# A change to a kernel

A Trainium2 kernel in raw Bass. Each change is traced through the code before it is run; then its result is given, and at the end why.

## The inputs

From the reference program:

~~~python
D_MODEL = 1024
BATCH = 1
SEQ = 512
DEPTH = 1
DEC_BATCH = 8
DEC_SEQ = 4
PAST_LEN = 256
PAGE_SIZE = 128
PLE_DIM = 256
D_FF = 2816
GLA_HEADS = 4
GLA_DK = 64
GLA_DV = 128
GLA_RANK = 16
GLA_GATE_TEMP = 16.0
GLA_CHUNK = 64
SB_HEADS = 8
SB_DH = 64
SB_QBLOCK = 128
SB_BIAS_INIT = -8.0
EPS = 1e-6
GLA_QK_W = GLA_HEADS * GLA_DK
GLA_V_W = GLA_HEADS * GLA_DV
SB_W = SB_HEADS * SB_DH
MIX_WIDTH = GLA_V_W + SB_W
IN_SIZES = (GLA_QK_W, GLA_QK_W, GLA_V_W, GLA_V_W, GLA_RANK, SB_W, SB_W, SB_W)
IN_WIDTH = 2 * GLA_QK_W + 2 * GLA_V_W + GLA_RANK + 3 * SB_W
kernel_name = 'hymba_gla_stickbreak_macaron_decoder_step'
_drawn_inputs = setup_inputs
def setup_inputs(seed: int = 0) -> dict:
    key = jax.random.key(seed)
    ks = jax.random.split(key, 40)
    n_pages = PAST_LEN // PAGE_SIZE
    used = DEC_BATCH * n_pages
    n_pool = used + used // 4
    def nrm(k, shape, scale=1.0):
        return jax.random.normal(k, shape, jnp.float32) * scale
    def gain(k, n):
        return 1.0 + nrm(k, (DEPTH, n), 0.05)
    page_table = jax.random.permutation(ks[0], n_pool)[:used].reshape(DEC_BATCH, n_pages).astype(jnp.int32)
    return {
        'x_prompt': nrm(ks[1], (BATCH, SEQ, D_MODEL)),
        'x_sample': nrm(ks[2], (DEC_BATCH, DEC_SEQ, D_MODEL)),
        'cache_sb_k': nrm(ks[3], (DEPTH, n_pool, PAGE_SIZE, SB_HEADS, SB_DH)),
        'cache_sb_v': nrm(ks[4], (DEPTH, n_pool, PAGE_SIZE, SB_HEADS, SB_DH)),
        'state_gla': nrm(ks[5], (DEPTH, DEC_BATCH, GLA_HEADS, GLA_DK, GLA_DV)),
        'page_table': page_table,
        'p_prompt': nrm(ks[6], (DEPTH, BATCH, SEQ, PLE_DIM)),
        'p_sample': nrm(ks[7], (DEPTH, DEC_BATCH, DEC_SEQ, PLE_DIM)),
        'f1_pre': gain(ks[8], D_MODEL),
        'f1_in': nrm(ks[9], (DEPTH, D_MODEL, 2 * D_FF), D_MODEL ** -0.5),
        'f1_out': nrm(ks[10], (DEPTH, D_FF, D_MODEL), D_FF ** -0.5),
        'f1_post': gain(ks[11], D_MODEL),
        'mix_pre': gain(ks[12], D_MODEL),
        'w_in': nrm(ks[13], (DEPTH, D_MODEL, IN_WIDTH), D_MODEL ** -0.5),
        'gate_w': nrm(ks[14], (DEPTH, GLA_RANK, GLA_QK_W), GLA_RANK ** -0.5),
        'gate_b': nrm(ks[15], (DEPTH, GLA_QK_W), 0.1),
        'gla_norm': gain(ks[16], GLA_DV),
        'sb_norm': gain(ks[17], SB_DH),
        'sb_bias': SB_BIAS_INIT + nrm(ks[28], (DEPTH, SB_HEADS), 0.1),
        'w_out': nrm(ks[18], (DEPTH, MIX_WIDTH, D_MODEL), MIX_WIDTH ** -0.5),
        'mix_post': gain(ks[19], D_MODEL),
        'f2_pre': gain(ks[20], D_MODEL),
        'f2_in': nrm(ks[21], (DEPTH, D_MODEL, 2 * D_FF), D_MODEL ** -0.5),
        'f2_out': nrm(ks[22], (DEPTH, D_FF, D_MODEL), D_FF ** -0.5),
        'f2_post': gain(ks[23], D_MODEL),
        'ple_pre': gain(ks[24], D_MODEL),
        'ple_w_gate': nrm(ks[25], (DEPTH, D_MODEL, D_MODEL), D_MODEL ** -0.5),
        'ple_w_up': nrm(ks[26], (DEPTH, PLE_DIM, D_MODEL), PLE_DIM ** -0.5),
        'ple_post': gain(ks[27], D_MODEL),
    }
def setup_inputs(seed=0):
    import zlib
    import numpy as np
    out = dict(_drawn_inputs(seed))
    spreads = {}
    factors = {'gla_norm': 3.476,
     'sb_bias': 8.0,
     'f2_pre': 2.957,
     'f2_post': 4.226,
     'ple_pre': 19.1,
     'ple_post': 3.482}
    for name, (base, spread) in spreads.items():
        noise = np.random.default_rng([zlib.crc32(name.encode()), seed]).standard_normal(out[name].shape)
        drawn = base * np.exp(spread * noise) if base else spread * noise
        out[name] = __import__('jax').numpy.asarray(drawn.astype(out[name].dtype))
    for name, factor in factors.items():
        out[name] = (out[name] * factor).astype(out[name].dtype)
    return out
~~~

## The kernel

This version passes the check below. Parts that the changes do not touch are left out, as marked.

~~~python
from contextlib import ExitStack
import concourse.bass as bass
from concourse import mybir
F32 = mybir.dt.float32
F32R = mybir.dt.float32r
I32 = mybir.dt.int32
U32 = mybir.dt.uint32
ALU = mybir.AluOpType
ACT = mybir.ActivationFunctionType
P = 128
D_MODEL = 1024
SEQ = 512
# ... lines 13 to 21 left out
GLA_HEADS, GLA_DK, GLA_DV, GLA_RANK = 4, 64, 128, 16
SB_HEADS, SB_DH = 8, 64
# ... lines 24 to 77 left out
def build(nc, a, o):
# ... lines 79 to 89 left out
    with ctx:
# ... lines 91 to 111 left out
        row_head = sb("row_head", [P, 4, SB_HEADS])
        head_mask = sb("head_mask", [P, SB_HEADS])
# ... lines 114 to 117 left out
        bias = sb("bias", [P, SB_HEADS])
# ... lines 119 to 133 left out
        extra = sb("extra", [P, 3 * 1280])
# ... lines 135 to 167 left out
        sb_z = [scratch(extra_flat, 0, [P, 1280]), raw[:, first_slot, 0:1280], scratch(spare[0], 0, [P, 1280]),
# ... lines 169 to 171 left out
        sb_s = [scratch(gone, 0, [P, 1280]), scratch(extra_flat, 1280, [P, 1280]), scratch(spare[1], 0, [P, 1280])]
# ... lines 173 to 181 left out
        Z_UNITS = [(0, 1, None), (0, 0, None), (0, 2, None), (1, 0, None), (1, 1, None), (1, 2, (0, 0)), (2, 0, None),
# ... lines 183 to 187 left out
        PAIR_READY = {p: n + 1 for n, (p, u, r) in enumerate(Z_UNITS) if u == 2}
# ... lines 189 to 235 left out
        names = """vec_in x_in0 x_in1 x_in2 x_in3 x_in4 x_in5 x_in6 x_in7 first_hi first_lo small_in first_in0 first_in1 first_in2 table_in page_in0 page_in1 page_in2 page_in3 page_in4 page_in5 page_in6 page_in7 vpage_in0 vpage_in1 vpage_in2 vpage_in3 vpage_in4 vpage_in5 vpage_in6 vpage_in7 vpage_in8 vpage_in9 vpage_in10 vpage_in11 vpage_in12 vpage_in13 vpage_in14 vpage_in15
# ... lines 237 to 241 left out
            z_full z_out z_masked abs_ready e_ready soft_log sp_ready c_full d_ready w_ready o_full o_out
# ... lines 243 to 246 left out
            og_full og_out wide_out on_full on_out sn_full sn_decayed sn_out
            gv_full gv_out so_out q_zero diag_half qz_ready k_stored v_stored nat_stored state_stored new_stored m_mid pg_ready pg_sig pg_out gg_ready m_sq m_norm m_ready sp_high_ready sp_low_ready sum_r_made nat_full nat_out ms_sq ms_sum ms_free ms_norm ms_ready half_full half_free y_half edge_sq pre_sq pre_add pre_ready pg_half""".split()
        sig = {n: sem(n) for n in names}
# ... lines 250 to 298 left out
        def _(sp):
# ... lines 300 to 323 left out
            def pages():
# ... lines 325 to 351 left out
                sp.wait_ge(sig["c_full"], 6)
# ... lines 353 to 397 left out
        def _(pe):
# ... lines 399 to 663 left out
            def outputs(p):
# ... lines 665 to 667 left out
                for hh in range(2):
# ... lines 669 to 675 left out
                    last.then_inc(sig["og_full"], 1)
            def z_unit(n):
# ... lines 678 to 681 left out
                elif n == 4:
                    pe.wait_ge(sig["og_out"], GLA_HEADS)
                    pe.wait_ge(sig["sn_out"], 8)
                else:
                    pe.wait_ge(sig["z_out"], n if n in (2, TURN) else n - 1)
# ... lines 687 to 728 left out
            for n in range(REST):
                if n == REST - 1:
                    z_unit(0)
                    z_unit(1)
                    pe.wait_ge(sig["z_out"], 1)
# ... lines 734 to 754 left out
            def natural(r):
                if r:
                    pe.wait_ge(sig["nat_out"], r)
                else:
                    pe.wait_ge(sig["og_out"], GLA_HEADS)
# ... lines 760 to 766 left out
            def prompt_sums(h):
# ... lines 768 to 785 left out
                both(PS[:, 6, 256:384], ones_r, 384, 128, stop=True).then_inc(sig["c_full"], 1)
            def prompt_out(p):
# ... lines 788 to 793 left out
                for j in range(4):
                    for wide in range(2 if j < 3 else 1):
                        for hh in range(2):
                            h = 2 * p + hh
                            out, w_ = PS[64 * hh:64 * hh + 64, 3], sb_z[h]
# ... lines 799 to 806 left out
            def head_sum(i):
# ... lines 808 to 813 left out
                elif i == 3:
                    pe.wait_ge(sig["d_ready"], SB_HEADS)
                elif i == 4:
                    pe.wait_ge(sig["d_ready"], SB_HEADS + 2)
# ... lines 818 to 826 left out
            def sample_z():
                pe.wait_ge(sig["setup_new"], 2)
                pe.wait_ge(sig["z_out"], TURN)
# ... lines 830 to 834 left out
            def sample_sums():
                pe.wait_ge(psum_free[T0["merge"] % 2], T0["merge"] // 2 + 1)
                pe.wait_ge(sig["sp_ready"], SB_HEADS + 2)
# ... lines 838 to 842 left out
                mm(PS[new, 1, 0:256], tri[new, new], s_new, start=True, stop=True).then_inc(sig["c_full"], 1)
# ... lines 844 to 848 left out
            for h in range(SB_HEADS):
# ... lines 850 to 869 left out
            pe.wait_ge(sig["w_ready"], SB_HEADS + 2)
# ... lines 871 to 905 left out
            pe.wait_ge(sig["o_out"], SB_HEADS // 2)
# ... lines 907 to 925 left out
        def _(act):
# ... lines 927 to 1032 left out
                return body
            def ffn(name, b, after):
                j = 2 * b + 1
                stage(f"{name}_down0", KD, down0)
                stage(f"{name}_up1", GROUPS[1], up(f"{name}_up1"))
                nc.scalar.preload_act_table_set("natural_log_exp_and_others")
                last = f"{name}_down1"
                stage(last, KD, down1(j), end=4)
                for c in range(4, KD):
                    t, quad, use = ticket(Step(c), last)
                    for nxt, c_ in edge_splits(last, after)[c]:
                        split_edge(nxt, c_, t)
                    if c < KD - 1:
                        down1(j)(Step(c), t, quad, use)
            nc.scalar.preload_act_table_set("natural_log_exp_and_others")
            act.dma_start(vec[:], a["vec"]).then_inc(sig["vec_in"], 16)
            for c0, c1, landed in FIRST:
                act.dma_start(raw[:, 0, c0:c1], a["f1_in"][0][:, c0:c1]).then_inc(landed, 16)
            act.wait_ge(sig["vec_in"], 16)
            for k in range(KD):
                act.wait_ge(sig[f"x_in{k}"], 16)
                c = VEC["f1_pre"] + k
                fn(a_hi[:, k, :], flat(x[:, k]), ACT.Copy, scale=vec[:, c:c + 1]).then_inc(sig["a_hi_ready"], 1)
                if k < 3:
                    c0, c1, landed = FIRST[k]
                    act.wait_ge(landed, 16)
                    fn(w_hi[:, 0, c0:c1], raw[:, 0, c0:c1], ACT.Copy).then_inc(sig["first_hi" if k < 2 else "split_hi"], 1)
                fn(flat(y[:, k]), flat(x[:, k]), ACT.Square).then_inc(sig["sq_ready"], 1)
            split(Step(0), "f1_up0", None)
            norm(0)
            nc.scalar.preload_act_table(ACT.Silu)
            up("f1_up0")(Step(0), *ticket(Step(0), "f1_up0"))
            stage("f1_up0", GROUPS[0], up("f1_up0"), first=1)
            ffn("f1", 0, [("in", 0), ("in", 1), ("in", 2), ("rest", 0)])
            edge(0, "mix_pre")
            norm(2, 1)
            def pair_decays(p):
                act.wait_ge(sig["cum_ready"], 2)
                fn(q_dec[p], cum[:, p, :], ACT.Exp, scale=1.0 / 16).then_inc(sig["eb_ready"], 1)
                fn(decay_last[:, p, 0:N_CH], cum[:, p, CH - 1:SEQ:CH], ACT.Exp, scale=1.0 / 16)
                fn(decay_last[:, p, N_CH:], cum[:, p, SEQ + DEC_SEQ - 1:T:DEC_SEQ], ACT.Exp,
                   scale=1.0 / 16).then_inc(sig["last_ready"], 1)
                act.wait_ge(sig["kl_diff"], p + 1)
                fn(kl, kl, ACT.Exp, scale=1.0 / 16).then_inc(sig["kl_exp"], 1)
            def level_exp(m):
                n_tok = T if (m - 1) % LEVELS < 2 else SEQ
                act.wait_ge(sig["lev_diff"], m)
                d_ = decay[m % 2][:, 0:n_tok]
                fn(d_, d_, ACT.Exp, scale=1.0 / 16).then_inc(sig["lev_exp"], 1)
            def outputs(p):
                act.wait_ge(sig["sn_decayed"], p + 1)
                for hh in range(2):
                    h = 2 * p + hh
                    act.wait_ge(sig["og_full"], h + 1)
                    fn(flat(y[:, h])[:, 0:SEQ], PS[:, 2 + hh, :], ACT.Copy).then_inc(sig["og_out"], 1)
            def keys_out(p):
                act.wait_ge(sig["klt_full"], p + 1)
                if p:
                    act.wait_ge(sig["u_full"], p)
                    act.wait_ge(sig["klb_ready"], p)
                fn(kl_nat, PS[:, 7, :].rearrange("p (c n) -> p c n", c=N_CH), ACT.Copy)
                fn(kl_new[:], PS[0:N_SAMPLE, 6, 64:64 + P], ACT.Copy).then_inc(sig["klt_out"], 1)
            act.wait_ge(sig["small_in"], 32)
            def logits(n):
                p, u, r = Z_UNITS[n]
                banks_ = unit_banks(n)
                act.wait_ge(sig["z_full"], n + 1)
                first, width = ((0, 512), (512, 384), (896, 384))[u]
                for hh in range(2):
                    h = 2 * p + hh
                    ins = fn(sb_z[h][:, first:first + width], PS[:, banks_[hh], 0:width], ACT.Identity,
                             bias=bias[:, h:h + 1], scale=SB_DH ** -0.5)
                if r is not None:
                    g, pg = r
                    c = 256 * pg + P * g
                    ins = fn(z_past[:, c:c + P], PS[:, banks_[0], 384:512], ACT.Copy)
                ins.then_inc(sig["z_out"], 1)
            def log_part(n, s_):
                act.wait_ge(sig["abs_ready"], n + 1)
                fn(s_, s_, ACT.Exp, scale=-1.0).then_inc(sig["e_ready"], 1)
# ... lines 1113 to 1122 stand in the diff
                    split(Step(n), "rest", T0["rest"] + n)
                if n == 1:
                    for p in range(2):
                        act.wait_ge(sig["la_abs"], p + 1)
                        fn(la_soft[p], la_soft[p], ACT.Exp, scale=-1.0).then_inc(sig["la_log"], 1)
                        act.wait_ge(sig["la_log"], 2 * p + 1)
                        fn(la_soft[p], la_soft[p], ACT.Ln, bias=1.0).then_inc(sig["la_log"], 1)
                elif n == 2:
                    pair_decays(0)
                    level_exp(1)
                elif 6 <= n <= 8:
                    r = n - 6
                    act.wait_ge(sig["gv_full"], r + 1)
                    if r < 2:
                        fn(gv_nat[:, 2 * r:2 * r + 2, :], PS[:, 6:8, :], ACT.Copy).then_inc(sig["gv_out"], 1)
                    else:
                        fn(gv_new, PS[0:N_SAMPLE, 6, :], ACT.Copy).then_inc(sig["gv_out"], 1)
                elif n in (9, 15):
                    keys_out(n // 15)
                elif n == 18:
                    for t in (T0["rest"] + 6, T0["rest"] + 7):
                        act.wait_ge(psum_free[t % 2], t // 2 + 1)
                    nc.scalar.preload_act_table(ACT.Silu)
                    fn(proj[:, GG:GG + 4], proj[:, GG:GG + 4], ACT.Silu).then_inc(sig["gg_ready"], 1)
                    nc.scalar.preload_act_table_set("natural_log_exp_and_others")
                elif n == 19:
                    outputs(0)
                    logits(0)
                    logits(1)
                    logits(2)
                if n in LEVEL_AFTER and n >= 3:
                    p, li = GLA_LEVELS[LEVEL_AFTER[n]]
                    if li and number(p, li) < 2 * LEVELS:
                        level_exp(number(p, li) + 1)
                if n == 9:
                    pair_decays(1)
            soft_part(0)
            outputs(1)
            soft_part(1)
            for n in range(3, Z_FIRST + 1):
                logits(n)
            def weight(n, w_):
                act.wait_ge(sig["d_ready"], n + 1)
                fn(w_, w_, ACT.Exp).then_inc(sig["w_ready"], 1)
            pairs = SB_HEADS // 2
            def head_square(i):
                if i >= 2:
                    full(act, T0["merge"] + i - 2)
                if i >= 4:
                    act.wait_ge(sig["o_out"], i - 3)
                n = T if i < 4 else SEQ
                fn(m_sq_buf[i % 2][:, 0:n], flat(y[:, i])[:, 0:n], ACT.Square).then_inc(sig["m_sq"], 1)
            def head_log(i):
                t = T0["merge"] + i
                full(act, t)
                if i >= 2:
                    act.wait_ge(sig["m_ready"], i - 1)
                if i < 4:
                    for half in range(2):
                        ins = fn(rstd[:, i % 2, half, :], PS[:, M_BANKS[i][half], 0:HALF], ACT.Ln, bias=eps[:],
                                 scale=1.0 / GLA_DV)
                else:
                    ins = fn(flat(rstd[:, i % 2])[:, 0:SEQ], PS[:, M_BANKS[i][0], :], ACT.Ln, bias=eps[:], scale=1.0 / SB_DH)
                ins.then_inc(psum_free[t % 2], 1)
            def head_root(i):
                t = T0["merge"] + i
                act.wait_ge(psum_free[t % 2], t // 2 + 1)
                r = flat(rstd[:, i % 2])[:, 0:T if i < 4 else SEQ]
                fn(r, r, ACT.Exp, scale=-0.5).then_inc(sig["m_norm"], 1)
            def head_high(i):
                act.wait_ge(sig["m_ready"], i + 1)
                if i == 0:
                    act.wait_ge(sig["n_out"], 2)
                elif i == 4:
                    act.wait_ge(sig["ms_ready"], 1)
                fn(a_hi[:, i, :], merged(i), ACT.Copy).then_inc(sig["a_hi_ready"], 1)
            for h in range(SB_HEADS):
                if h + 2 < SB_HEADS:
                    soft_part(h + 2)
                elif h == 6:
                    log_part(SB_HEADS, s_past)
                    log_part(SB_HEADS + 1, s_new)
# ... lines 1205 to 1207 left out
                weight(h, sb_z[h])
# ... lines 1209 to 1224 left out
            weight(SB_HEADS, w_past)
            weight(SB_HEADS + 1, w_new)
# ... lines 1227 to 1311 left out
        def _(dve):
# ... lines 1313 to 1549 left out
            def level_scores(g):
# ... lines 1551 to 1563 left out
                mask = level_mask[:, li - 1, :].bitcast(U32)
# ... lines 1565 to 1568 left out
            def new_keys(p):
                dve.wait_ge(sig["klt_out"], p + 1)
                if p:
                    dve.wait_ge(sig["sn_full"], 4 * p)
                v.tensor_tensor(kl_batch, kl_new[:].unsqueeze(1).broadcast_to([N_SAMPLE, DEC_BATCH, P]),
                                batch_mask[0:N_SAMPLE, :].unsqueeze(2).broadcast_to([N_SAMPLE, DEC_BATCH, P]),
                                ALU.mult).then_inc(sig["klb_ready"], 1)
            def chunk_states(p):
                dve.wait_ge(sig["u_full"], p + 1)
                dve.wait_ge(sig["last_ready"], p + 1)
                v.tensor_copy(state[p][:, 0, :], PS[:, 7, 0:P]).then_inc(sig["state_ready"], 1)
                for c in range(1, N_CH):
                    dve.wait_ge(sig["state_ready"], N_CH * p + c)
                    v.scalar_tensor_tensor(state[p][:, c, :], state[p][:, c - 1, :], decay_last[:, p, c:c + 1],
                                           PS[:, 7, c * P:(c + 1) * P], ALU.mult, ALU.add).then_inc(sig["state_ready"], 1)
            def sample_states(p, part):
                dve.wait_ge(sig["sn_full"], 4 * p + part + 1)
                dve.wait_ge(sig["sn_decayed"], p + 1)
                for hh in range(2):
                    r = slice(64 * hh, 64 * hh + 64)
                    src = PS[r, 7, :].rearrange("p (b h v) -> p b h v", b=2, h=2)[:, :, hh, :]
                    st_ = state_new[p][r, 2 * part:2 * part + 2, :]
                    ins = v.tensor_tensor(st_, src, st_, ALU.add)
                ins.then_inc(sig["sn_out"], 1)
            def sample_outs(p):
                dve.wait_ge(sig["on_full"], p + 1)
                dve.wait_ge(sig["sn_decayed"], p + 1)
                src = PS[:, 6, 0:64].rearrange("p (b h t) -> p h b t", h=2, t=DEC_SEQ)
                dst = y[:, 2 * p:2 * p + 2].rearrange("p k a t -> p k (a t)")[:, :, SEQ:T].rearrange(
                    "p k (b t) -> p k b t", t=DEC_SEQ)
                v.tensor_copy(dst, src).then_inc(sig["on_out"], 1)
            for n in range(REST):
                if n + 1 < REST:
                    split(Step(n), "rest")
                if n == 1:
                    log_decays()
                elif n == 2:
                    pair_diffs(0)
                    level_diff(1)
                    pair_products(0)
                if n in LEVEL_AFTER and n >= 3:
                    g = LEVEL_AFTER[n]
                    p, li = GLA_LEVELS[g]
                    if li:
                        level_q(number(p, li))
                    level_scores(g - 1)
                    if li and number(p, li) < 2 * LEVELS:
                        level_diff(number(p, li) + 1)
                elif n == 18:
                    level_scores(2 * LEVELS + 1)
                    dve.wait_ge(sig["masks_made"], 2)
                    dve.wait_ge(sig["att_out"], 2 * (LEVELS + 1))
                    for dst, mask in ((ones_r, ones), (tri_r, tri), (ident_r, ident), (neg_r, neg_diag)):
                        ins = v.tensor_copy(dst, mask[:])
                    ins.then_inc(sig["sum_r_made"], 1)
                if n == 9:
                    pair_diffs(1)
                    new_keys(0)
                elif n == 10:
                    chunk_states(0)
                    sample_outs(0)
                    pair_products(1)
                elif 11 <= n <= 14:
                    sample_states(0, n - 11)
                elif n == 15:
                    new_keys(1)
                elif n == 16:
                    chunk_states(1)
                    sample_outs(1)
                elif n >= 17:
                    sample_states(1, n - 17)
                t, quad, use = ticket(Step(n), "rest")
                full(dve, t)
                v.tensor_tensor(proj[:, REST_TILE[n]], banks(quad, 0, 2), rstd[:, 0], ALU.mult).then_inc(psum_free[quad], 1)
            sample_states(1, 3)
            def natural_out(r):
                dve.wait_ge(sig["nat_full"], r + 1)
                if r == 0:
                    v.tensor_copy(new_nat[:, 1], PS[0:N_SAMPLE, 6, :])
                v.tensor_copy(v_nat[:, r], PS[:, 3, :]).then_inc(sig["nat_out"], 1)
# ... lines 1649 to 1654 stand in the diff
                    dve.wait_ge(sig["c_full"], n - 1)
                s_ = sb_s[n % 3]
                v.tensor_copy(sp_high[n % 2][0], s_[:, 0:512])
                v.tensor_copy(sp_high[n % 2][1], s_[:, 512:1280]).then_inc(sig["sp_high_ready"], 1)
            def low(n):
                dve.wait_ge(sig["sp_high_ready"], n + 1)
                for high_, first, end in zip(sp_high[n % 2], (0, 512), (512, 1280)):
                    ins = v.tensor_tensor(sp_low[n % 3][:, first:end], sb_s[n % 3][:, first:end], high_.bitcast(F32),
                                          ALU.subtract)
                ins.then_inc(sig["sp_low_ready"], 1)
            def exponents(h):
                z_ = sb_z[h]
                dve.wait_ge(sig["c_full"], h + 1)
                v.tensor_tensor(z_[:, 0:512], z_[:, 0:512], PS[:, 4, :], ALU.subtract)
                v.tensor_tensor(z_[:, 512:1280].rearrange("p (a n) -> p a n", a=2),
                                z_[:, 512:1280].rearrange("p (a n) -> p a n", a=2), PS[:, 5:7, 0:384],
                                ALU.subtract).then_inc(sig["d_ready"], 1)
            def pair_out(p):
                dve.wait_ge(sig["o_full"], p + 1)
                v.tensor_copy(flat(y[:, 4 + p])[:, 0:SEQ], PS[:, 3, :]).then_inc(sig["o_out"], 1)
            pairs = SB_HEADS // 2
            new = slice(0, N_SAMPLE)
            cols = bias_cols.rearrange("p g k n -> p (g k n)")
            def sample_logits():
                dve.wait_ge(sig["setup_new"], 2)
                dve.wait_ge(sig["z_full"], TURN + 1)
                v.scalar_tensor_tensor(z_past.rearrange("p (a n) -> p a n", a=2),
                                       PS[:, unit_banks(TURN)[0], :].rearrange("p (a n) -> p a n", a=2), SB_DH ** -0.5,
                                       cols.unsqueeze(1).broadcast_to([P, 2, 256]), ALU.mult,
                                       ALU.add).then_inc(sig["zs_out"], 1)
                dve.wait_ge(sig["zs_full"], 1)
                v.scalar_tensor_tensor(z_new, PS[new, 7, 0:256], SB_DH ** -0.5, cols[new, :], ALU.mult,
                                       ALU.add).then_inc(sig["zs_out"], 1)
                dve.wait_ge(sig["zs_out"], 2)
                v.tensor_tensor(z_new, z_new, neg_cols.rearrange("p g k n -> p (g k n)"), ALU.add).then_inc(sig["z_masked"], 1)
                v.scalar_tensor_tensor(s_past, z_past, -1.0, z_past, ALU.mult, ALU.max).then_inc(sig["abs_ready"], 1)
                dve.wait_ge(sig["z_masked"], 1)
                v.scalar_tensor_tensor(s_new, z_new, -1.0, z_new, ALU.mult, ALU.max).then_inc(sig["abs_ready"], 1)
# ... lines 1693 to 1698 stand in the diff
            for h in range(SB_HEADS):
                exponents(h)
                if h + 1 < SB_HEADS:
                    low(h + 1)
                if h == 0:
                    natural_out(1)
                    natural_out(2)
                elif h == 1:
                    natural_out(3)
# ... lines 1708 to 1713 stand in the diff
                elif h == 6:
                    softplus(SB_HEADS, z_past, s_past)
                    softplus(SB_HEADS + 1, z_new, s_new)
                if h % 2 == 0 and h:
                    pair_out(h // 2 - 1)
            def sample_wide(g):
                dve.wait_ge(sig["n_out"], g + 1)
                v.tensor_tensor(o_wide[:, g].rearrange("p (h d) -> p h d", h=SB_HEADS),
                                PS[:, (2, 7)[g], :].rearrange("p (h d) -> p h d", h=SB_HEADS),
                                head_mask[:].unsqueeze(2).broadcast_to([P, SB_HEADS, SB_DH]),
                                ALU.mult).then_inc(sig["wide_out"], 1)
            def sample_out():
                dve.wait_ge(sig["n_out"], 3)
                v.tensor_copy(y[:, 4:8].rearrange("p k a t -> p k (a t)")[:, :, SEQ:T],
                              PS[:, 6, 0:128].rearrange("p (k n) -> p k n", k=4)).then_inc(sig["so_out"], 1)
            def head_low(i):
                dve.wait_ge(sig["a_hi_ready"], A_BASE[2] + i + 1)
                v.tensor_tensor(a_lo[:, i, :], merged(i), a_hi[:, i, :].bitcast(F32),
                                ALU.subtract).then_inc(sig["a_lo_ready"], 1)
            def head_norm(i):
                m_, c = merged(i)[:, 0:T if i < 4 else SEQ], (VEC["gla_norm"] if i < 4 else VEC["sb_norm"])
                dve.wait_ge(sig["m_norm"], i + 1)
                out = v.scalar_tensor_tensor(m_, m_, vec[:, c:c + 1], flat(rstd[:, i % 2])[:, 0:T if i < 4 else SEQ],
                                             ALU.mult, ALU.mult)
                if i < 4:
                    out.then_inc(sig["m_mid"], 1)
                    dve.wait_ge(sig["m_mid"], i + 1)
                    dve.wait_ge(sig["gg_ready"], 1)
                    out = v.tensor_tensor(m_, m_, flat(proj[:, GG + i]), ALU.mult)
                out.then_inc(sig["m_ready"], 1)
            head_norm(0)
            dve.wait_ge(sig["c_full"], SB_HEADS + 1)
            v.tensor_tensor(w_past, z_past, PS[:, 0, :], ALU.subtract).then_inc(sig["d_ready"], 1)
            v.tensor_tensor(w_new, z_new, PS[new, 1, 0:256], ALU.subtract).then_inc(sig["d_ready"], 1)
            head_norm(1)
            pair_out(pairs - 1)
            head_norm(2)
            sample_wide(0)
            head_norm(3)
            sample_wide(1)
            head_norm(4)
            head_norm(5)
            sample_out()
            head_low(0)
            head_low(1)
            head_norm(6)
            head_norm(7)
            c = VEC["sb_norm"]
            dve.wait_ge(sig["ms_norm"], 1)
            v.scalar_tensor_tensor(mixed_new(), mixed_new(), vec[:, c:c + 1], m_new.rearrange("p (k n) -> p k n", k=4),
                                   ALU.mult, ALU.mult).then_inc(sig["ms_ready"], 1)
            for i in range(2, KD):
                head_low(i)
            split_edge("out", 1)
            split_edge("out", 2)
            split_edge("out", 3)
            dve.wait_ge(sig["p_hi_ready"], 1)
            v.tensor_tensor(p_lo[:], p_raw[:], p_hi[:].bitcast(F32), ALU.subtract).then_inc(sig["p_lo_ready"], 1)
            for c in range(3):
                split_edge("f2_up0", c)
            edge(1, "mix_post", "f2_pre", 3, mix_half)
            n, t, quad, use = F_TILES, *ticket(Step(0), "f2_up0")
            for half in range(2):
                dve.wait_ge(sig["rstd_ready"], 2 * 4 + half)
                if half:
                    full(dve, t)
                else:
                    dve.wait_ge(sig["h_lo_ready"], n)
                    dve.wait_ge(sig["x_ready"], 16 + 16)
                for c, dst in enumerate((gs, us)):
                    ins = v.tensor_tensor(dst[:, half, :], half_bank(quad, c, half), rstd[:, 0, half, :], ALU.mult)
                    if half:
                        ins.then_inc(psum_free[quad] if c else sig["g_ready"], 1)
                if half == 0:
                    ins.then_inc(sig["half_free"], 1)
                    edge_rest(1)
            split_edge("f2_up0", 3)
            dve.wait_ge(psum_free[quad], use + 1)
            up_tail(n, 0)
            for c in (1, 2):
# ... lines 1794 to 1864 left out
        def _(pool):
# ... lines 1866 to 1924 left out
            picks = ident[:].rearrange("p (b h t) -> p b h t", b=4, h=SB_HEADS)
            then(g.tensor_tensor(row_pick[:], picks[:, :, 0], picks[:, :, 1], ALU.add))
            for h in range(2, SB_HEADS):
# ... lines 1928 to 1983 left out
            pool.wait_ge(sig["og_full"], GLA_HEADS)
# ... lines 1985 to 2008 left out
_OUTS = [(P, KD, T), None, (P, 4, T), (1, 1, SEQ, SB_HEADS, SB_DH), (1, 1, GLA_HEADS, GLA_DK, GLA_DV),
         (1, DEC_BATCH, DEC_SEQ, SB_HEADS, SB_DH), (1, DEC_BATCH, GLA_HEADS, GLA_DK, GLA_DV)]
def kernel(**inputs):
# ... lines 2012 to 2036 left out
    data["bias"] = np.broadcast_to(i["sb_bias"][0], (P, SB_HEADS))
# ... lines 2038 to 2054 left out
    return (y[:SEQ].reshape(1, SEQ, D_MODEL), y[SEQ:].reshape(DEC_BATCH, DEC_SEQ, D_MODEL),
            k[:SEQ].reshape(1, 1, SEQ, SB_HEADS, SB_DH), r["out_3"], r["out_4"],
            k[SEQ:].reshape(1, DEC_BATCH, DEC_SEQ, SB_HEADS, SB_DH), r["out_5"], r["out_6"])
~~~

## The check

Each version is built for the chip and then run in the instruction-level simulator with its race detector on. The run must end, and the outputs must be finite and agree with the reference within bounds. A version can fail by a data race, a semaphore race, a deadlock, NaN or inf, wrong values, a read of memory that it has not written, or a refusal by the build. The simulator fills memory that was never written with NaN and refuses most reads of bytes that still belong to an earlier tile.

## Change 1, to the kernel above

~~~diff
--- before.py
+++ after.py
@@ -1113,10 +1113,11 @@
                 act.wait_ge(sig["e_ready"], n + 1)
                 fn(s_, s_, ACT.Ln, bias=1.0).then_inc(sig["soft_log"], 1)
             def soft_part(h):
-                act.wait_ge(sig["z_out"], PAIR_READY[h // 2])
-                if h >= 3:
-                    act.wait_ge(sig["c_full"], h - 2)
-                fn(sb_s[h % 3], sb_z[h], ACT.Abs).then_inc(sig["abs_ready"], 1)
+                if h % 2 == 0:
+                    act.wait_ge(sig["z_out"], PAIR_READY[h // 2])
+                    if h >= 3:
+                        act.wait_ge(sig["c_full"], h - 2)
+                    fn(sb_s[h % 3], sb_z[h], ACT.Abs).then_inc(sig["abs_ready"], 1)
                 log_part(h, sb_s[h % 3])
             for n in range(REST):
                 if n + 1 < REST:
@@ -1649,6 +1650,10 @@
             def softplus(n, z_, s_):
                 dve.wait_ge(sig["soft_log"], n + 1)
                 v.scalar_tensor_tensor(s_, z_, 0.0, s_, ALU.max, ALU.add).then_inc(sig["sp_ready"], 1)
+            def magnitude(n, z_):
+                dve.wait_ge(sig["z_out"], PAIR_READY[n // 2])
+                dve.wait_ge(sig["abs_ready"], n)
+                v.tensor_scalar(sb_s[n % 3].bitcast(U32), z_.bitcast(U32), 0x7FFFFFFF, None, ALU.bitwise_and).then_inc(sig["abs_ready"], 1)
             def high(n):
                 dve.wait_ge(sig["sp_ready"], n + 1)
                 if n >= 2:
@@ -1693,6 +1698,8 @@
             softplus(0, sb_z[0], sb_s[0])
             high(0)
             low(0)
+            dve.wait_ge(sig["og_full"], GLA_HEADS)
+            magnitude(1, sb_z[1])
             natural_out(0)
             softplus(1, sb_z[1], sb_s[1])
             high(1)
@@ -1708,6 +1715,8 @@
                 if h + 2 < SB_HEADS:
                     softplus(h + 2, sb_z[h + 2], sb_s[(h + 2) % 3])
                     high(h + 2)
+                if h % 2 == 0 and h + 3 < SB_HEADS:
+                    magnitude(h + 3, sb_z[h + 3])
                 if h == 5:
                     sample_logits()
                     split(Step(-1), "out")
~~~

### Trace

1. The hunks, in order.
- ACT `soft_part(h)`: for odd h, the waits on `z_out` and `c_full` and the `Abs` into `sb_s[h % 3]` go. `log_part` stays.
- DVE gains `magnitude(n, z_)`: waits on `z_out` and `abs_ready`, then a U32 AND with 0x7FFFFFFF from `sb_z[n]` into `sb_s[n % 3]`, 1280 columns, incrementing `abs_ready`.
- DVE start: after `low(0)`, a wait `og_full >= 4` and `magnitude(1, sb_z[1])`.
- DVE loop: after `softplus(h+2)` and `high(h+2)`, `magnitude(h+3)` for even h with h+3 < 8.

2. Coverage of heads. Odd h in `soft_part` is 1, 3, 5, 7. DVE makes 1 before the loop, then h=0 gives 3, h=2 gives 5, h=4 gives 7; h=6 gives 9, excluded. Every removed Abs has exactly one replacement, with slots 1, 0, 2, 1 as before.

3. Can two increments of `abs_ready` meet the same wait? ACT `Abs(0)` makes 1. `magnitude(1)` waits for 1 and makes 2. ACT `log_part(1, ...)` does `act.wait_ge(sig["abs_ready"], n + 1)`, value 2, before ACT issues `Abs(2)` (value 3). `magnitude(3)` waits for 3 and makes 4; `log_part(3)` waits for 4 before `Abs(4)` makes 5. Then 6 by DVE, 7 by ACT, 8 by DVE. The sample pair makes 9 and 10 in `sample_logits()` at DVE h=5, after DVE `magnitude(7)` at h=4, so on the same queue after 8. The two engines alternate strictly and each hand-over has a wait.

4. Deadlock at the start. ACT order is `soft_part(0)`, `outputs(1)`, `soft_part(1)`, `logits(3)` onward. DVE order is `sample_states(1, 3)`, `softplus(0)`, `high(0)`, `low(0)`, `og_full >= 4`, `magnitude(1)`, `natural_out(0)`. `softplus(0)` needs `soft_log` 1, which comes from `soft_part(0)`, before any new wait. `magnitude(1)` needs `z_out >= PAIR_READY[0]`: units 0, 1, 2 are pair 0 and u == 2 is at n=2, so 3, given by `logits(0..2)` at n == 19.
Does PE's fourth `og_full` depend on something DVE does after this point? The first later DVE work is `natural_out(0)`, whose producer `natural(0)` waits `og_out >= 4`, and that ACT copy itself waits `og_full` 4. So the printed chain runs from `og_full` to `natural_out`. The body of PE `outputs` is partly left out; ACT reaches `outputs(1)` in the same state as before, and DVE has already finished everything up to `low(0)`. A PE wait there on later DVE work could have been, for example, on `sp_ready` of later heads or on a later `nat_out`, and `softplus(1)` needs ACT past `outputs(1)`, which needs `og_full` 4. `nat_out` follows `og_out` likewise. No cycle.

5. Deadlock in the loop. At DVE h=0, `softplus(2)` waits `soft_log` 3, so ACT has run `Abs(2)` after `z_out >= PAIR_READY[1]` = 6. Then `magnitude(3)` finds `z_out` 6 and `abs_ready` 3 already met. ACT meanwhile waits `d_ready` 1 in `weight(0)`, given by `exponents(0)` earlier. ACT h=1 `soft_part(3)` needs `abs_ready` 4, issued by DVE before its h=1 `exponents(1)`; nothing between needs `soft_log` 4. Middle trip h=2: `softplus(4)` implies `abs_ready` 5 and pair 2 ready, so `magnitude(5)` runs at once. Last, h=4: `softplus(6)` implies 7, so `magnitude(7)` runs. None of these waits asks for anything not already implied.

6. Reuse of `sb_s`, for the removed wait `c_full >= h - 2`. For `magnitude(3)` it was 1; DVE `exponents(0)` does `dve.wait_ge(sig["c_full"], h + 1)`, value 1, earlier on its own queue. For 5 it was 3, and `exponents(2)` waits 3. For 7 it was 5, and `exponents(4)` waits 5. The slot's former occupants are heads 0, 2 and 4. Closed.

7. First write of `sb_s[1]`, that is `extra` columns 1280 to 2559, now on DVE. ACT used to reach it after `outputs(1)`, so after `sn_decayed` 2 and `og_full` 4. DVE has waited `sn_decayed` 2 in `sample_states(1, ...)`, `u_full` 2 in `chunk_states(1)`, `sn_full` 8 in `sample_states(1, 3)`, `att_out` at 18, and now `og_full` 4. ACT's own earlier uses of those bytes: `abs_ready >= 1` is the completion of `Abs(0)`, and the Trainium skill's pages on PSUM and TensorE state that ScalarE's queue is strict FIFO. The only ACT data copies between `Abs(0)` and the old `Abs(1)` are the exponential and log of slot 0 and `outputs(1)`, which reads PSUM and writes `y`. Left-out Pool and SP code using `extra` cannot be checked, but the printed ordering waits match those the ACT write had.

8. Reads of `sb_z[n]`. `magnitude` waits for the pair's z units, written by ACT with `ins.then_inc(sig["z_out"], 1)` on the last copy of each unit. Units 0 to 2 cover columns 0:512, 512:896, 896:1280, so all 1280 columns of head 1 exist. The later writer of `sb_z[n]` is `exponents(n)`, on DVE after `softplus(n)`, which waits `soft_log` n+1, itself after `abs_ready` n+1. So that write follows the read's completion.

9. Does ACT `Exp` still see finished data without its own `z_out` wait? `log_part(h)` waits `abs_ready` h+1, attached to the AND itself. `softplus(n)` runs on DVE after `soft_log` n+1, which covers the AND's write and also `z_out`.

10. Is the AND legal and right? Input and output are SBUF, 4-byte, equal shapes, one source, one immediate; `mask = level_mask[...].bitcast(U32)` shows U32 views in use. The Trainium skill's page on DVE scalar operands says AND is exact on the 32-bit lane and that a bit-mode immediate is a raw 32-bit pattern. So 0x7FFFFFFF clears the sign and gives |z|, equal to `Abs`. If the immediate were instead rounded as fp32 it would become 0x4F000000 and spoil the values; nothing printed shows that encoding, and it remains the residual doubt. The result, read as F32 by ACT, needs no conversion. No PSUM is touched, so no bank question arises.

11. Weighing. Semaphore order alternates cleanly, every dropped wait has a counterpart on DVE, and no cycle appears. The riskiest access is `magnitude(1)` writing `sb_s[1]` in `extra`, closed by `dve.wait_ge(sig["og_full"], GLA_HEADS)` with the earlier `sn_full` and `sn_decayed` waits. The forecast is a pass, with the integer immediate and the left-out users of `extra` as remaining risks.

Verdict before the run: it passes the check (chance of passing: 82 in 100).

### Result

The version passed the check. It also gave the right result on a Trainium2 chip.

## Why change 1 passed

A near version failed with a data race:

~~~text
RaceCondition: Single-core race (core 0)
WRITE(extra) without proper synchronization with prior op READ(extra) which is PE instruction #4637, but this WRITE is only synchronized with PE instructions through #4634.
Prior Instruction I-3963 :  PE Matmult out=[dt.float32@PS_set+1152:[[4096, 128], [1, 128]]] in=[dt.float32@extra_set+2304:[[3840, 64], [1, 128]], dt.float32@rstd_set+544:[[1088, 64], [1, 128]]] start_tensor_calc=False stop_tensor_calc=True tile_size=(64, 128) tile_position=(0, 0) 
[cut]
~~~

From that version to this one:

~~~diff
--- before.py
+++ after.py
@@ -1696,8 +1696,9 @@
                 dve.wait_ge(sig["z_masked"], 1)
                 v.scalar_tensor_tensor(s_new, z_new, -1.0, z_new, ALU.mult, ALU.max).then_inc(sig["abs_ready"], 1)
-            magnitude(1, sb_z[1])
             softplus(0, sb_z[0], sb_s[0])
             high(0)
             low(0)
+            dve.wait_ge(sig["og_full"], GLA_HEADS)
+            magnitude(1, sb_z[1])
             natural_out(0)
             softplus(1, sb_z[1], sb_s[1])
~~~

The delicate place is the first `sb_s[1]` write, `scratch(extra_flat, 1280, [P, 1280])`. Those columns of `extra` are still operands of PE's GLA output matmuls. ACT's `Abs` for head 1 used to follow `outputs(1)`, whose `act.wait_ge(sig["og_full"], h + 1)` reaches 4. The change moves that write to DVE, which does not inherit ACT's wait. None of DVE's earlier printed waits names `og_full`.

The new `dve.wait_ge(sig["og_full"], GLA_HEADS)` restores the order. PE raises `og_full` with `last.then_inc(sig["og_full"], 1)` on the matmul that ends each head, so 4 means that all output matmuls are complete.

The near version called `magnitude(1, sb_z[1])` before `softplus(0, ...)`, without that wait. Its message names a PE matmul reading `extra_set+2304`, with 128 columns inside 1280 to 2559, and writing `PS_set+1152`, in bank 2. That fits `PS[:, 2 + hh, :]` with `hh` 0. The write was ordered only through PE #4634 and the read is #4637. The message as printed does not name the writing instruction; it is likely `magnitude(1)`.

The rule comes from the message and the code: a write must be ordered after every earlier read of its bytes. The bitwise AND itself is exact by the skill page on DVE scalar operands.

The trace in hindsight. Step 7 decided it. It found that `sb_s[1]` lies in `extra` columns 1280 to 2559, that ACT had been covered by `og_full` 4, and that DVE now waits for the same value. Step 11 named that access as the riskiest.



Step 10's doubt over the immediate is settled: the version passed the check and gave the right result on the chip. Steps 4 and 7 rested partly on left-out lines, the body of PE `outputs` and other users of `extra`. The pass shows no cycle and no reported race there.

To carry over. When a write to aliased scratch moves to another engine, list every wait the old engine had passed before it, including those inside neighbouring helpers such as `outputs(1)`. Check that the new engine waits for the last reader of those bytes before its first write.
